# A change to a kernel

A Trainium2 kernel in Tile. Each change is traced through the code before it is run; then its result is given, and at the end why.

## The inputs

From the reference program:

~~~python
D_MODEL = 1024
BATCH = 1
SEQ = 512
DEPTH = 2
N_EVEN = (DEPTH + 1) // 2
N_ODD = DEPTH // 2
D_A = D_MODEL // 2
D_B = D_MODEL // 2
CONV_A = 31
CONV_B = 3
D_IN_EVEN = 2 * D_A + 3 * D_B
D_RNN = D_MODEL
RNN_BLOCK = 256
RNN_HEADS = D_RNN // RNN_BLOCK
CONV_C = 4
LRU_C = 8.0
N_EXPERTS = 16
N_EXPERT_GROUPS = 4
EXPERTS_PER_GROUP = N_EXPERTS // N_EXPERT_GROUPS
TOP_K = 2
D_EXPERT = D_MODEL
MOE_BLOCK = 128
LN_EPS = 1e-5
ALPHA = (2.0 * DEPTH) ** 0.25
BETA = (8.0 * DEPTH) ** -0.25
kernel_name = "hybrid_conformer_shortconv_rglru_grouped_moe_deepnorm"
_drawn_inputs = setup_inputs
def setup_inputs(seed: int = 0) -> dict:
    key = jax.random.key(seed)
    ks = jax.random.split(key, 26)
    nrm = lambda k, shape, s: jax.random.normal(k, shape, jnp.float32) * s
    a0 = jax.random.uniform(ks[19], (N_ODD, D_RNN), jnp.float32, 0.9, 0.999)
    s0 = a0 ** (1.0 / LRU_C)
    lam = jnp.log(s0) - jnp.log1p(-s0)
    return {
        "x": nrm(ks[0], (BATCH, SEQ, D_MODEL), 1.0),
        "ln1_g": 1.0 + nrm(ks[1], (DEPTH, D_MODEL), 0.02),
        "ln1_b": nrm(ks[2], (DEPTH, D_MODEL), 0.02),
        "ln2_g": 1.0 + nrm(ks[3], (DEPTH, D_MODEL), 0.02),
        "ln2_b": nrm(ks[4], (DEPTH, D_MODEL), 0.02),
        "even_w_in": nrm(ks[5], (N_EVEN, D_MODEL, D_IN_EVEN), D_MODEL ** -0.5),
        "even_a_dw": nrm(ks[6], (N_EVEN, CONV_A, D_A), CONV_A ** -0.5),
        "even_a_dw_b": nrm(ks[7], (N_EVEN, D_A), 0.02),
        "even_a_ln_g": 1.0 + nrm(ks[8], (N_EVEN, D_A), 0.02),
        "even_a_ln_b": nrm(ks[9], (N_EVEN, D_A), 0.02),
        "even_b_dw": nrm(ks[10], (N_EVEN, CONV_B, D_B), CONV_B ** -0.5),
        "even_w_out": nrm(ks[11], (N_EVEN, D_A + D_B, D_MODEL), BETA * (D_A + D_B) ** -0.5),
        "odd_w_in": nrm(ks[12], (N_ODD, D_MODEL, 2 * D_RNN), D_MODEL ** -0.5),
        "odd_c_dw": nrm(ks[13], (N_ODD, CONV_C, D_RNN), CONV_C ** -0.5),
        "odd_c_dw_b": nrm(ks[14], (N_ODD, D_RNN), 0.02),
        "odd_w_gate_a": nrm(ks[15], (N_ODD, RNN_HEADS, RNN_BLOCK, RNN_BLOCK), RNN_BLOCK ** -0.5),
        "odd_b_gate_a": nrm(ks[16], (N_ODD, RNN_HEADS, RNN_BLOCK), 0.02),
        "odd_w_gate_x": nrm(ks[17], (N_ODD, RNN_HEADS, RNN_BLOCK, RNN_BLOCK), RNN_BLOCK ** -0.5),
        "odd_b_gate_x": nrm(ks[18], (N_ODD, RNN_HEADS, RNN_BLOCK), 0.02),
        "odd_lam": lam,
        "odd_w_out": nrm(ks[20], (N_ODD, D_RNN, D_MODEL), BETA * D_RNN ** -0.5),
        "w_router": nrm(ks[21], (D_MODEL, N_EXPERTS), D_MODEL ** -0.5),
        "b_router": nrm(ks[22], (N_EXPERTS,), 0.01),
        "moe_w1": nrm(ks[23], (DEPTH, N_EXPERTS, D_MODEL, D_EXPERT), D_MODEL ** -0.5),
        "moe_w3": nrm(ks[24], (DEPTH, N_EXPERTS, D_MODEL, D_EXPERT), D_MODEL ** -0.5),
        "moe_w2": nrm(ks[25], (DEPTH, N_EXPERTS, D_EXPERT, D_MODEL), BETA * D_EXPERT ** -0.5),
    }
def setup_inputs(seed=0):
    import zlib
    import numpy as np
    out = dict(_drawn_inputs(seed))
    spreads = {}
    factors = {'even_a_ln_g': 3.03, 'even_a_ln_b': 4.335, 'odd_b_gate_a': 32.962, 'odd_b_gate_x': 8.0}
    for name, (base, spread) in spreads.items():
        noise = np.random.default_rng([zlib.crc32(name.encode()), seed]).standard_normal(out[name].shape)
        drawn = base * np.exp(spread * noise) if base else spread * noise
        out[name] = __import__('jax').numpy.asarray(drawn.astype(out[name].dtype))
    for name, factor in factors.items():
        out[name] = (out[name] * factor).astype(out[name].dtype)
    return out
~~~

## The kernel

This version passes the check below. Parts that the changes do not touch are left out, as marked.

~~~python
import math
from collections import deque
from contextlib import ExitStack
import concourse.bass as bass
import concourse.tile as tile
from concourse import mybir
from concourse.bass import ds
from concourse.masks import make_identity
from concourse._compat import with_exitstack
F32 = mybir.dt.float32
F32R = mybir.dt.float32r
BF = mybir.dt.bfloat16
I32 = mybir.dt.int32
AF = mybir.ActivationFunctionType
OP = mybir.AluOpType
AX = mybir.AxisListType
P = 128
T = 512
NT = T // P
D = 1024
KD = D // P
HALF = 512
E = 16
NG = 4
EPG = E // NG
# ... lines 26 to 33 stand in the diff
    def __init__(self, k, cap):
        self.k, self.cap = k, cap
        self.queue, self.live, self.ready = deque(), deque(), deque()
        self.lead = 0
        self.lo = k.nc.vector
    def plan(self, n, src):
        self.queue.append((n, src))
    def plan_cols(self, w, c):
        self.plan(KD, pt(w)[:, :, c * P:(c + 1) * P])
    def plan_rows(self, w, k):
        self.plan(1, pt(w)[:, k:k + 1])
    def plan_expert(self, w1, w3, w2):
        for h in range(2):
            for k in range(0, KD, 2):
                for w in (w1, w3):
                    self.plan(2, pt(w)[:, k:k + 2, h * HALF:(h + 1) * HALF])
        for k in range(KD):
            self.plan_rows(w2, k)
    def pump(self, cap=None):
        while self.queue and len(self.live) < (self.cap if cap is None else cap):
            n, src = self.queue.popleft()
            raw = self.k.V([P, n, D // n], F32, "raw")
            self.k.nc.sync.dma_start(raw, src)
            self.live.append((n, raw))
    def split(self):
# ... lines 59 to 61 left out
        wh = self.k.V([P, n, D // n], F32R, "wh")
        wl = self.k.V([P, n, D // n], F32R, "wl")
        self.k.nc.scalar.activation(wh, raw, AF.Copy)
        self.lo.tensor_tensor(wl, raw, wh.bitcast(F32), op=OP.subtract)
        self.pump()
        return wh, wl
    def get(self):
        w = self.ready.popleft() if self.ready else self.split()
        while len(self.ready) < self.lead and (self.live or self.queue):
            self.ready.append(self.split())
        return w
class Trunk:
    def __init__(self, ctx, tc, I, out, dbg=None):
        self.tc, self.nc, self.I, self.out = tc, tc.nc, I, out
        self.dbg = dbg or {}
        self.cp = ctx.enter_context(tc.tile_pool(name="consts", bufs=1))
        self.vp = ctx.enter_context(tc.tile_pool(name="vp", bufs=NV))
# ... lines 79 to 83 left out
        self.ws = Stream(self, 4)
# ... lines 85 to 87 left out
    def take(self, pool, shape, dt, s, tag):
# ... lines 89 to 91 left out
        if key not in self.kept:
            self.kept[key] = pool.tile(list(shape), dt, name=self.nm(s), tag=tag)
        return self.kept[key]
    def V(self, shape, dt=F32, s="v"):
        return self.take(self.vp, shape, dt, s, "v")
    def W(self, shape, dt=F32, s="w"):
        return self.take(self.wp, shape, dt, s, "w")
    def bank(self, shape=(P, HALF), s="b"):
        return self.take(self.pp, shape, F32, s, "b")
    def C(self, shape, dt=F32, s="c"):
        n = self.nm(s)
        return self.cp.tile(shape, dt, name=n, tag=n)
    def S(self, shape, dt=F32, s="s", bufs=3):
        return self.sp.tile(shape, dt, name=self.nm(s), tag=s, bufs=bufs)
    def hilo(self, hi, lo, src):
        self.nc.scalar.activation(hi, src, AF.Copy)
        self.nc.vector.tensor_tensor(lo, src, hi.bitcast(F32), op=OP.subtract)
    def consts(self):
# ... lines 110 to 115 stand in the diff
        nc.gpsimd.affine_select(out=self.tri, in_=self.ones, pattern=[[1, P]], compare_op=OP.is_gt,
                                fill=0.0, base=0, channel_multiplier=-1)
        it = self.C([P, P], F32)
        nc.gpsimd.iota(it, pattern=[[1, P]], base=0, channel_multiplier=0,
                       allow_small_or_imprecise_dtypes=True)
        self.iota = self.C([P, P], BF)
        nc.vector.tensor_copy(self.iota, it)
        ip = self.C([P, 1], F32)
        nc.gpsimd.iota(ip, pattern=[[0, 1]], base=0, channel_multiplier=1,
                       allow_small_or_imprecise_dtypes=True)
        self.dum = self.C([P, 2], F32)
        nc.vector.tensor_scalar(self.dum[:, 0:1], ip, float(T), None, op0=OP.add)
        nc.vector.tensor_scalar(self.dum[:, 1:2], self.dum[:, 0:1], -1.0, None, op0=OP.mult)
        self.desc = self.C([P, E], F32)
        nc.vector.tensor_scalar(self.desc, it[:, 0:E], -1.0, float(E), op0=OP.mult, op1=OP.add)
        self.aux = self.C([P, NT, E, 6], BF)
        for t in range(NT):
            nc.gpsimd.memset(self.aux[:, t, :, 0:1], float(t))
        nc.vector.tensor_copy(self.aux[:, :, :, 1:2].rearrange("p t e o -> p (t e o)"),
                              ip[:, 0:1].broadcast_to([P, NT * E]))
        nc.gpsimd.memset(self.aux[:, :, :, 2:3], 1.0)
        self.mhalf = self.C([P, 8], F32)
        nc.vector.memset(self.mhalf, -0.5)
        self.wr = self.C([P, KD, E], F32)
        nc.gpsimd.dma_start(self.wr, pt(self.I["w_router"]))
# ... lines 141 to 155 stand in the diff
            for c in range(4):
                nc.tensor.transpose(ps[:, c], src[:, (c0 + c) * P:(c0 + c + 1) * P], self.ident)
            nc.vector.tensor_copy(res[:, c0:c0 + 4, :], ps[:, :, 0:n])
        return res
    def bcast_rows(self, vec, s):
# ... lines 161 to 193 stand in the diff
        return res
    def mm3(self, ps, pairs):
        nc = self.nc
        n = len(pairs)
        for i, ((ah, al), (bh, bl)) in enumerate(pairs):
            nc.tensor.matmul(ps, ah, bh, start=(i == 0), stop=False)
            nc.tensor.matmul(ps, ah, bl, start=False, stop=False)
        for i, ((ah, al), (bh, bl)) in enumerate(pairs):
            nc.tensor.matmul(ps, al, bh, start=False, stop=(i == n - 1))
    def project_in(self, xT, w):
        wh, wl = w
        ps = self.bank()
        self.mm3(ps, [((wh[:, k], wl[:, k]), xT[k]) for k in range(KD)])
# ... lines 207 to 219 stand in the diff
                for h in range(2):
                    nc.tensor.matmul(self.po[t][h], a, w[:, 0, h * HALF:(h + 1) * HALF],
                                     start=(first and i == 0 and a is mh and w is wh),
                                     stop=(last and i == len(ks) - 1 and w is wl))
    def out_finish(self, t, x, g, b):
        nc = self.nc
        z = self.V([P, D], F32, "z")
        for h, ps in enumerate(self.po.pop(t)):
            sl = slice(h * HALF, (h + 1) * HALF)
            nc.vector.scalar_tensor_tensor(z[:, sl], x[:, sl], ALPHA, ps, op0=OP.mult, op1=OP.add)
        self.layer_norm(z, z, g, b)
        return z
    def plan_even(self):
        self.order0 = []
        for i in range(4):
# ... lines 235 to 249 stand in the diff
            acc = self.bank(s="cv")
            nc.vector.tensor_scalar(acc, av, prm[:, i, W_A + 30:W_A + 31], prm[:, i, B_A:B_A + 1],
                                    op0=OP.mult, op1=OP.add)
            yield
            for s in range(1, 31):
                nc.vector.scalar_tensor_tensor(acc[:, s:], av[:, 0:T - s], prm[:, i, 30 - s:31 - s],
                                               acc[:, s:], op0=OP.mult, op1=OP.add)
                yield
            sb = self.W([P, T], F32, "cacc")
            nc.scalar.activation(sb, acc, AF.Copy)
            self.conv[i] = sb
        def conv_g(i, av):
            acc = self.W([P, T], F32, "cacc")
            nc.scalar.activation(acc, av, AF.Identity, bias=prm[:, i, B_A:B_A + 1],
                                 scale=prm[:, i, W_A + 30:W_A + 31])
            self.conv[i] = acc
            for s in range(1, 31):
                tmp = self.W([P, T], F32, "ctmp")
                nc.scalar.activation(tmp[:, 0:T - s], av[:, 0:T - s], AF.Copy, scale=prm[:, i, 30 - s:31 - s])
                nc.gpsimd.tensor_tensor(acc[:, s:], acc[:, s:], tmp[:, 0:T - s], op=OP.add)
                yield
        def taps(n):
            while n > 0 and (active or todo):
                while todo and len(active) < 2:
                    active.append(todo.popleft())
                g = active.pop(0)
                try:
                    next(g)
                    active.append(g)
                    n -= 1
                except StopIteration:
                    pass
# ... lines 282 to 288 stand in the diff
                i = c - 4
                av = self.W([P, T], F32, "av")
                nc.scalar.activation(av, ps, AF.Sigmoid)
                nc.vector.tensor_tensor(av, av, pend.pop("val"), op=OP.mult)
                if i == 0:
                    side = conv_g(i, av)
                else:
                    todo.append(conv_v(i, av))
            elif c >= 16:
                i = c - 16
                cx = pend.pop("c")
                nc.vector.tensor_tensor(cx, cx, ps, op=OP.mult)
                y = self.W([P, T], F32, "by")
                nc.vector.tensor_scalar(y, cx, prm[:, i, W_B + 2:W_B + 3], None, op0=OP.mult)
                for s in (1, 2):
                    nc.vector.scalar_tensor_tensor(y[:, s:], cx[:, 0:T - s], prm[:, i, W_B + 2 - s:W_B + 3 - s],
# ... lines 305 to 309 left out
            else:
                i = c - 8
                y = pend.pop("y")
                nc.vector.tensor_tensor(y, y, ps, op=OP.mult)
                m = self.V([P, 2, T], F32R, "mixb")
                self.hilo(m[:, 0], m[:, 1], y)
                self.mixb[4 + i] = m
            taps(6)
            for _ in range(2):
                if side is not None and next(side, 0) == 0:
                    side = None
        while side is not None:
            if next(side, 0) == 0:
                side = None
        taps(10 ** 6)
    def even_out(self, prm, x_src, g, b):
        nc = self.nc
        G_A, BE_A = 32, 33
        nt, am = {}, {}
        def norm(t):
# ... lines 330 to 336 stand in the diff
            ps = self.bank([P, 4, P])
            for i in range(4):
                nc.tensor.transpose(ps[:, i], nt[t][:, i * P:(i + 1) * P], self.ident)
            sl = self.W([P, 4, P], F32, "sl")
            for i in range(4):
                nc.scalar.activation(sl[:, i], ps[:, i], AF.Silu,
                                     bias=prm[:, i, BE_A:BE_A + 1], scale=prm[:, i, G_A:G_A + 1])
            am[t] = self.V([P, 2, 4, P], F32R, "mixa")
            self.hilo(am[t][:, 0], am[t][:, 1], sl)
        def mix(k, t):
            if k < 4:
# ... lines 348 to 376 stand in the diff
        for c in (8, 9):
            ws.plan_cols(w_in, c)
        for hp in range(2):
            for w in (I["odd_w_gate_a"], I["odd_w_gate_x"]):
                ws.plan(4, w[0][2 * hp:2 * hp + 2].rearrange("h (k p) n -> p (h k) n", p=P))
            for c in ((10, 11, 12) if hp == 0 else (13, 14, 15)):
                ws.plan_cols(w_in, c)
        for c in range(8):
            ws.plan_cols(w_in, c)
        for k in self.korder(1):
            ws.plan_rows(I["odd_w_out"][0], k)
    def lru_scale(self, lam):
        nc, n = self.nc, KD
        t = self.C([P, 8, n])
# ... lines 391 to 395 left out
        nc.vector.reciprocal(t[:, 4], t[:, 4])
# ... lines 397 to 399 left out
        for c in range(17, 0, -2):
            nc.vector.tensor_tensor(t[:, 6], t[:, 6], t[:, 5], op=OP.mult)
            nc.vector.tensor_scalar(t[:, 6], t[:, 6], 1.0 / c, None, op0=OP.add)
        nc.vector.tensor_tensor(t[:, 6], t[:, 6], t[:, 4], op=OP.mult)
        nc.vector.tensor_scalar(t[:, 7], t[:, 0], 0.0, LRU_C / 2, op0=OP.max, op1=OP.mult)
# ... lines 405 to 489 stand in the diff
        self.acc = self.tc.dram_tile([T + P, D], F32, name=self.nm("acc"))
# ... lines 491 to 497 stand in the diff
        for h in range(2):
            ps = self.bank()
            for i in range(4):
# ... lines 501 to 507 stand in the diff
        for k in range(KD):
            nc.tensor.matmul(self.lg[:, t], xT[:, k], self.wr[:, k], start=(k == 0), stop=(k == KD - 1))
        ax = self.V([P, D], F32, "ax")
        nc.scalar.activation(ax, x1, AF.Copy, scale=ALPHA)
        nc.gpsimd.dma_start(self.acc[t * P:(t + 1) * P], ax)
    def route(self):
        nc, v = self.nc, self.nc.vector
        G4 = NT * NG
        def s(n, w=None, dt=F32):
            nm = self.nm("rt")
            return self.sp.tile([P, NT, n] if w is None else [P, n, w], dt, name=nm, tag=f"rt{n}_{w}_{dt}",
                                bufs={E: 8, 1: 8}.get(n if w is None else 0, 3))
        def b(ap, n):
            return ap.broadcast_to([P, ap.shape[1], n])
# ... lines 522 to 535 left out
        v.tensor_tensor(L, L, b(m, E), op=OP.subtract)
        th = s(E)
        nc.scalar.activation(th, L, AF.Tanh, scale=0.5)
# ... lines 539 to 546 left out
        v.tensor_tensor(pb, pb, b(sm, E), op=OP.mult)
# ... lines 548 to 554 left out
        _, sel = first_max(gs, NG)
# ... lines 556 to 566 left out
        A = s(E)
        v.tensor_tensor(A, a1, a2, op=OP.add)
        ab = s(E, None, BF)
        v.tensor_copy(ab, A)
        ps = self.bank([P, 2, NT, E], "ps")
# ... lines 572 to 584 left out
        v.tensor_tensor(a1, a1, b(m1, E), op=OP.mult)
        v.tensor_tensor(a2, a2, b(m2, E), op=OP.mult)
# ... lines 587 to 593 left out
    def extra_blocks(self):
        nc, v = self.nc, self.nc.vector
        cnt = self.S([P, 4, E], F32, "cnt", bufs=2)
# ... lines 597 to 602 left out
        ni = self.S([P, 1], I32, "ni", bufs=2)
# ... lines 604 to 606 left out
    def slots(self, cols):
        nc, v = self.nc, self.nc.vector
        n = len(cols)
        ps = self.bank([P, n, 6], "sl")
        for i, (pos, aux) in enumerate(cols):
            S = self.W([P, NT, P], BF, "S")
            for t in range(NT):
# ... lines 614 to 620 stand in the diff
        v.scalar_tensor_tensor(sc[:, 0:n, 0:1], sx[:, 0:n, 0:1], float(P), sx[:, 0:n, 1:2], op0=OP.mult, op1=OP.add)
# ... lines 622 to 630 stand in the diff
            out=xe, out_offset=None, in_=self.x1d[:, :],
            in_offset=bass.IndirectOffsetOnAxis(ap=slot[0], axis=0))
        return xe
    def expert_in(self, xe):
        nc = self.nc
        th = self.V([P, KD, P], F32R, "xeh")
        tl = self.V([P, KD, P], F32R, "xel")
        for h in range(2):
            ps = self.bank([P, 4, P])
            for i in range(4):
                k = 4 * h + i
                nc.tensor.transpose(ps[:, i], xe[:, k * P:(k + 1) * P], self.ident)
            self.hilo(th[:, 4 * h:4 * h + 4], tl[:, 4 * h:4 * h + 4], ps)
        return th, tl
    def mm_unit(self, pss, stat, w, first, last):
        nc = self.nc
        wh, wl = w
# ... lines 648 to 654 left out
    def expert(self, xeT, get, hook):
        nc = self.nc
        th, tl = xeT
        xs = [(th[:, k], tl[:, k]) for k in range(KD)]
# ... lines 659 to 672 left out
        for u in range(24):
# ... lines 674 to 681 left out
            else:
                if u == 16:
                    ys = [self.bank(s="y0"), self.bank(s="y1")]
# ... lines 685 to 691 left out
    def scatter(self, ys, slot):
        nc = self.nc
        y = self.V([P, D], F32, "y")
        for h in range(2):
            nc.scalar.activation(y[:, h * HALF:(h + 1) * HALF], ys[h], AF.Identity, scale=slot[2])
        nc.gpsimd.indirect_dma_start(
            out=self.acc[:, :], out_offset=bass.IndirectOffsetOnAxis(ap=slot[1], axis=0),
            in_=y, in_offset=None, compute_op=OP.add)
    def moe(self, layer):
        nc, tc = self.nc, self.tc
        slots, nxt = {}, {}
        def fill(es):
            for e, s in zip(es, self.slots([(self.pos[:, :, e], lambda t, e=e: self.aux[:, t, e])
                                            for e in es])):
                slots[e] = s
        fill([0])
        nxt["xe"] = self.gather(slots[0])
        fill([1, 2, 3])
        nxt[0] = self.expert_in(nxt.pop("xe"))
        self.extra_blocks()
        self.ws.cap = 24
        for e in range(E):
            if e == E - 1:
                with tc.If(self.nextra > 0):
                    it = self.S([P, 1], F32, "it", bufs=1)
                    nc.vector.memset(it, 0.0)
                    self.kept = {}
                    with tc.For_i(0, self.nextra, 1):
                        self.extra(layer, it)
                    self.kept = None
            def hook(u):
                if u == 0 and e + 1 < E:
                    nxt["xe"] = self.gather(slots[e + 1])
                if u == 4 and e % 4 == 1 and e + 3 < E:
                    fill(list(range(e + 3, e + 7)))
                if u == 13 and e + 1 < E:
# ... lines 728 to 737 stand in the diff
        g = self.S([P, 4], F32, "xg", bufs=1)
        v.tensor_scalar(f[:, 0], self.cum, it, None, op0=OP.is_le)
        v.tensor_reduce(g[:, 0:1], f[:, 0], axis=AX.X, op=OP.add)
        v.tensor_tensor(f[:, 0], f[:, 0], self.cum, op=OP.mult)
        v.tensor_reduce(g[:, 1:2], f[:, 0], axis=AX.X, op=OP.max)
        v.tensor_tensor(g[:, 2:3], g[:, 1:2], it, op=OP.subtract)
        v.tensor_scalar(g[:, 2:3], g[:, 2:3], float(P), -float(P + 1), op0=OP.mult, op1=OP.add)
        v.tensor_scalar(it, it, 1.0, None, op0=OP.add)
        ei = self.S([P, 1], I32, "xei", bufs=1)
# ... lines 747 to 749 left out
        v.tensor_scalar(f[:, 1], self.desc, g[:, 3:4], None, op0=OP.is_equal)
        t = self.S([P, NT, E], F32, "xp", bufs=1)
        v.scalar_tensor_tensor(t, self.pos, 1.0, f[:, 1:2].broadcast_to([P, NT, E]), op0=OP.add, op1=OP.mult)
        pos = self.S([P, NT], F32, "xpos", bufs=1)
# ... lines 754 to 762 left out
        slot, = self.slots([(pos, lambda t: a6[:, t])])
        xe = self.gather(slot)
        st = Stream(self, 1)
        st.lead = 0
# ... lines 767 to 769 left out
    def auxT(self):
        t = self.W([P, NT, 6, E], F32, "xat")
        for i in range(NT):
# ... lines 773 to 775 left out
def build(ctx, tc, I, out, dbg=None, stop=None):
    k = Trunk(ctx, tc, I, out, dbg)
    nc = tc.nc
    ctx.enter_context(tc.manual_schedule())
    ws = k.ws
    xt = []
    for t in range(NT):
        x = k.V([P, D], F32, "x")
        nc.sync.dma_start(x, I["x"][0][t * P:(t + 1) * P])
        xt.append(x)
    k.plan_even()
    for layer in range(2):
        for e in range(E):
            ws.plan_expert(I["moe_w1"][layer][e], I["moe_w3"][layer][e], I["moe_w2"][layer][e])
# ... lines 790 to 852 stand in the diff
        'moe_w1', 'moe_w3', 'moe_w2']
_OUT = ((1, 512, 1024), 'float32')
def kernel(**inputs):
    import numpy as _np
    import concourse.bacc as _bacc
# ... lines 858 to 862 left out
    for name in _INS:
        a = _np.ascontiguousarray(inputs[name])
        arrays[f"in_{name}_dram"] = a
        aps[name] = nc.dram_tensor(f"in_{name}_dram", a.shape, _mybir.dt.from_np(a.dtype), kind="ExternalInput").ap()
    shape, dtype = _OUT
    out = nc.dram_tensor("out_0_dram", shape, _mybir.dt.from_np(_np.dtype(dtype)), kind="ExternalOutput").ap()
# ... lines 869 to 872 left out
~~~

## The check

Each version is built for the chip and then run in the instruction-level simulator with its race detector on. The run must end, and the outputs must be finite and agree with the reference within bounds. A version can fail by a data race, a semaphore race, a deadlock, NaN or inf, wrong values, a read of memory that it has not written, or a refusal by the build. The simulator fills memory that was never written with NaN and refuses most reads of bytes that still belong to an earlier tile. Tile gives a tile its slot at its first write; tiles of one tag take their slots in the order in which the code first writes them, while other ready work may be reordered; a deadlock over slots is found when the kernel is built.

## Change 1, to the kernel above

~~~diff
--- before.py
+++ after.py
@@ -26,8 +26,8 @@
 EPS = 1e-5
 ALPHA = 4.0 ** 0.25
 LRU_C = 8.0
-NV = 42
-NW = 12
+NV = 39
+NW = 18
 def pt(ap, p=P):
     return ap.rearrange("(k p) n -> p k n", p=p)
 class Stream:
@@ -110,6 +110,8 @@
         nc = self.nc
         self.ident = self.C([P, P])
         make_identity(nc, self.ident)
+        self.identr = self.C([P, P], F32R)
+        nc.vector.tensor_copy(self.identr, self.ident)
         self.ones = self.C([P, P], BF)
         nc.vector.memset(self.ones, 1.0)
         self.tri = self.C([P, P], BF)
@@ -141,15 +143,16 @@
         self.br = self.C([P, E], F32)
         br = self.I["b_router"]
         nc.gpsimd.dma_start(self.br, bass.AP(tensor=br.tensor, offset=br.offset, ap=[[0, P], [1, E]]))
-    def channel_params(self, rows, width):
-        nc = self.nc
-        n = sum(r.shape[0] for r in rows)
+    def param_rows(self, rows, width, q):
         src = self.V([P, 1024], F32, "prow")
-        nc.gpsimd.memset(src, 0.0)
+        self.nc.vector.memset(src[:, 0:width], 0.0)
         o = 0
         for r in rows:
-            nc.gpsimd.dma_start(src[o:o + r.shape[0], 0:width], r)
+            q.dma_start(src[o:o + r.shape[0], 0:width], r)
             o += r.shape[0]
+        return src, width, o
+    def channel_params(self, src, width, n):
+        nc = self.nc
         res = self.C([P, width // P, n])
         for c0 in range(0, width // P, 4):
             ps = self.bank([P, 4, P], "pp")
@@ -161,33 +164,33 @@
         t = self.V([P, D], F32, s)
         self.nc.gpsimd.dma_start(t, bass.AP(tensor=vec.tensor, offset=vec.offset, ap=[[0, P], [1, D]]))
         return t
-    def stats(self, src, width):
+    def stats(self, parts):
         nc = self.nc
         st = self.S([P, 2, 6], F32, "bst")
-        n = width // HALF
-        for h in range(n):
-            nc.vector.bn_stats(st[:, h], src[:, h * HALF:(h + 1) * HALF])
-        mv = self.S([P, 4], F32, "mv")
-        nc.vector.bn_aggr(mv[:, 0:2], st[:, 0:n])
+        for h, q in enumerate(parts):
+            nc.vector.bn_stats(st[:, h], q)
+        mv = self.S([P, 5], F32, "mv", bufs=4)
+        nc.vector.bn_aggr(mv[:, 0:2], st[:, 0:len(parts)])
         nc.vector.tensor_scalar(mv[:, 2:3], mv[:, 1:2], EPS, None, op0=OP.add)
         nc.gpsimd.tensor_tensor(mv[:, 3:4], mv[:, 2:3], self.mhalf[:, 0:1], op=OP.pow)
         return mv
+    def halves(self, z):
+        return [z[:, h * HALF:(h + 1) * HALF] for h in range(2)]
     def layer_norm(self, o, z, g, b):
         nc = self.nc
-        mv = self.stats(z, D)
+        mv = self.stats(self.halves(z))
         nc.vector.scalar_tensor_tensor(o, z, mv[:, 0:1], g, op0=OP.subtract, op1=OP.mult)
         nc.vector.scalar_tensor_tensor(o, o, mv[:, 3:4], b, op0=OP.mult, op1=OP.add)
-    def transpose_in(self, xt, gb=None):
-        nc = self.nc
+    def turn_in(self, pss, x, t):
+        for k in range(KD):
+            self.nc.tensor.transpose(pss[k][:, t * P:(t + 1) * P], x[:, k * P:(k + 1) * P], self.ident)
+    def split_in(self, pss, gb=None):
         res = []
-        for k in range(KD):
+        for k, ps in enumerate(pss):
             th = self.V([P, 2, T], F32R, "xT")
-            ps = self.bank()
-            for t in range(NT):
-                nc.tensor.transpose(ps[:, t * P:(t + 1) * P], xt[t][:, k * P:(k + 1) * P], self.ident)
             if gb is not None:
                 v = self.W([P, T], F32, "xv")
-                nc.scalar.activation(v, ps, AF.Identity, bias=gb[:, k, 1:2], scale=gb[:, k, 0:1])
+                self.nc.scalar.activation(v, ps, AF.Identity, bias=gb[:, k, 1:2], scale=gb[:, k, 0:1])
                 ps = v
             self.hilo(th[:, 0], th[:, 1], ps)
             res.append((th[:, 0], th[:, 1]))
@@ -207,13 +210,16 @@
         return ps
     def out_begin(self, korder):
         self.wo, self.wo_left, self.po = {}, list(korder), {}
+    def out_weights(self, n):
+        for _ in range(min(n, len(self.wo_left))):
+            self.wo[self.wo_left.pop(0)] = self.ws.get()
     def out_part(self, t, ks, mix, first, last):
         nc = self.nc
         if first:
             self.po[t] = [self.bank(), self.bank()]
         for i, k in enumerate(ks):
             while k not in self.wo:
-                self.wo[self.wo_left.pop(0)] = self.ws.get()
+                self.out_weights(1)
             mh, ml = mix(k, t)
             wh, wl = self.wo[k]
             for a, w in ((mh, wh), (ml, wh), (mh, wl)):
@@ -235,15 +241,18 @@
             self.order0 += [i, 4 + i]
         for i in range(4):
             self.order0 += [12 + i, 16 + i, 8 + i]
-        for c in self.order0:
+        ks = self.korder(0)
+        for idx, c in enumerate(self.order0):
             self.ws.plan_cols(self.I["even_w_in"][0], c)
-        for k in self.korder(0):
-            self.ws.plan_rows(self.I["even_w_out"][0], k)
+            if idx >= 16:
+                for _ in range(2):
+                    self.ws.plan_rows(self.I["even_w_out"][0], ks.pop(0))
     def korder(self, layer):
         return list(range(KD)) if layer else [4, 5, 6, 7, 0, 1, 2, 3]
     def conv_mixer(self, xT, prm):
-        nc = self.nc
+        nc, ws = self.nc, self.ws
         W_A, B_A, W_B = 0, 31, 34
+        self.out_begin(self.korder(0))
         self.mixb, self.conv = {}, {}
         todo, active = deque(), []
         def conv_v(i, av):
@@ -282,7 +291,12 @@
         side = None
         pend = {}
         for idx, c in enumerate(self.order0):
-            ps = self.project_in(xT, self.ws.get())
+            ws.lo = nc.vector if idx < 3 else nc.gpsimd
+            if idx == 14:
+                ws.cap = 6
+            ps = self.project_in(xT, ws.get())
+            if idx >= 16:
+                self.out_weights(2)
             if c < 4:
                 pend["val"] = ps
             elif c < 8:
@@ -330,7 +344,7 @@
             ps = self.bank()
             for i in range(4):
                 nc.tensor.transpose(ps[:, i * P:(i + 1) * P], self.conv[i][:, t * P:(t + 1) * P], self.ident)
-            mv = self.stats(ps, HALF)
+            mv = self.stats([ps])
             nt[t] = self.W([P, HALF], F32, "nt")
             nc.vector.tensor_scalar(nt[t], ps, mv[:, 0:1], mv[:, 3:4], op0=OP.subtract, op1=OP.mult)
         def back(t):
@@ -348,29 +362,33 @@
                 return am[t][:, 0, k], am[t][:, 1, k]
             return tuple(self.mixb[k][:, j, t * P:(t + 1) * P] for j in range(2))
         A, B = [0, 1, 2, 3], [4, 5, 6, 7]
-        self.out_begin(self.korder(0))
+        x1 = {}
+        def finish(t):
+            x1[t] = self.out_finish(t, x_src(t), g, b)
+        self.out_part(0, B, mix, True, False)
+        self.out_part(1, B, mix, True, False)
         norm(0)
         norm(1)
-        self.out_part(0, B, mix, True, False)
+        self.out_part(2, B, mix, True, False)
         back(0)
         norm(2)
-        self.out_part(1, B, mix, True, False)
         back(1)
         norm(3)
+        self.out_part(0, A, mix, False, True)
         back(2)
-        self.out_part(0, A, mix, False, True)
-        x0 = self.out_finish(0, x_src(0), g, b)
+        finish(0)
         back(3)
         self.out_part(1, A, mix, False, True)
-        x1 = self.out_finish(1, x_src(1), g, b)
-        self.router_tile(0, x0)
-        self.out_part(2, B + A, mix, True, True)
-        x2 = self.out_finish(2, x_src(2), g, b)
-        self.router_tile(1, x1)
-        self.out_part(3, B + A, mix, True, True)
-        x3 = self.out_finish(3, x_src(3), g, b)
-        self.router_tile(2, x2)
-        self.router_tile(3, x3)
+        finish(1)
+        self.out_part(2, A, mix, False, True)
+        self.router_tile(0, x1.pop(0))
+        finish(2)
+        self.out_part(3, B, mix, True, False)
+        self.router_tile(1, x1.pop(1))
+        self.out_part(3, A, mix, False, True)
+        self.router_tile(2, x1.pop(2))
+        finish(3)
+        self.router_tile(3, x1.pop(3), True)
     def plan_odd(self):
         I, ws = self.I, self.ws
         w_in = I["odd_w_in"][0]
@@ -405,85 +423,101 @@
         nc.vector.scalar_tensor_tensor(t[:, 7], t[:, 6], LRU_C, t[:, 7], op0=OP.mult, op1=OP.add)
         return t[:, 7]
     def rglru_mixer(self, xT, prm, lsc):
-        nc = self.nc
+        nc, ws, v = self.nc, self.ws, self.nc.vector
         W_C, B_C, B_GA, B_GX = 0, 4, 5, 6
         hs, self.mixo = {}, {}
         xc, xch = {}, {}
         wg = {}
-        def gate_weights(hp):
-            wg[hp] = (self.ws.get(), self.ws.get())
+        work = deque()
+        def recurrence(h, tp, sq, t1):
+            hv = self.V([P, 2, T], F32, "hv")
+            for i in range(2):
+                aa = self.W([P, T], F32, "aa")
+                v.tensor_scalar(tp[i], tp[i], 1.0, None, op0=OP.add)
+                v.reciprocal(tp[i], tp[i])
+                yield 3.7
+                v.tensor_scalar(aa, tp[i], 2.0, -1.0, op0=OP.mult, op1=OP.add)
+                v.tensor_tensor(tp[i], tp[i], sq[i], op=OP.mult)
+                v.tensor_tensor(t1[i], t1[i], tp[i], op=OP.mult)
+                yield 1.6
+                v.tensor_tensor_scan(hv[:, i], aa, t1[i], 0.0, op0=OP.mult, op1=OP.add)
+                hs[2 * h + i] = hv[:, i]
+                yield 1.1
+        def spend(budget, until=None):
+            while work and (until not in hs if until is not None else budget > 0):
+                c = next(work[0], None)
+                if c is None:
+                    work.popleft()
+                else:
+                    budget -= c
         def gates(h):
-            js = (2 * h, 2 * h + 1)
-            tp, t1 = {}, {}
-            for j in js:
-                for w, dst, bias in ((wg[h // 2][0], tp, B_GA), (wg[h // 2][1], t1, B_GX)):
+            tp, sq, t1 = [], [], []
+            for i in range(2):
+                j = 2 * h + i
+                got = []
+                for w, bias in ((wg[h // 2][0], B_GA), (wg[h // 2][1], B_GX)):
                     wh, wl = w
-                    c0, k0 = (j % 2) * P, 2 * (h % 2)
+                    c0, k0 = i * P, 2 * (h % 2)
                     ps = self.bank()
-                    self.mm3(ps, [((wh[:, k0 + i, c0:c0 + P], wl[:, k0 + i, c0:c0 + P]), xch[2 * h + i])
-                                  for i in range(2)])
+                    self.mm3(ps, [((wh[:, k0 + q, c0:c0 + P], wl[:, k0 + q, c0:c0 + P]), xch[2 * h + q])
+                                  for q in range(2)])
                     s = self.W([P, T], F32, "gt")
                     nc.scalar.activation(s, ps, AF.Sigmoid, bias=prm[:, j, bias:bias + 1])
-                    dst[j] = s
-                nc.scalar.activation(tp[j], tp[j], AF.Tanh, scale=lsc[:, j:j + 1])
-                nc.gpsimd.tensor_tensor(t1[j], t1[j], xc.pop(j), op=OP.mult)
-            rr, aa = {}, {}
-            for j in js:
-                rr[j] = self.W([P, T], F32, "rr")
-                nc.vector.tensor_scalar(rr[j], tp[j], 1.0, None, op0=OP.add)
-                nc.vector.reciprocal(rr[j], rr[j])
-                aa[j] = self.W([P, T], F32, "aa")
-                nc.vector.tensor_scalar(aa[j], rr[j], 2.0, -1.0, op0=OP.mult, op1=OP.add)
-            for j in js:
-                nc.scalar.activation(tp[j], tp[j], AF.Sqrt, scale=4.0)
-            hv = self.V([P, 2, T], F32, "hv")
-            for j in js:
-                nc.vector.tensor_tensor(rr[j], rr[j], tp[j], op=OP.mult)
-                nc.vector.tensor_tensor(t1[j], t1[j], rr[j], op=OP.mult)
-                nc.vector.tensor_tensor_scan(hv[:, j % 2], aa[j], t1[j], 0.0, op0=OP.mult, op1=OP.add)
-                hs[j] = hv[:, j % 2]
+                    got.append(s)
+                nc.scalar.activation(got[0], got[0], AF.Tanh, scale=lsc[:, j:j + 1])
+                nc.gpsimd.tensor_tensor(got[1], got[1], xc.pop(j), op=OP.mult)
+                tp.append(got[0])
+                t1.append(got[1])
+            for i in range(2):
+                s = self.W([P, T], F32, "sq")
+                nc.scalar.activation(s, tp[i], AF.Sqrt, scale=4.0)
+                sq.append(s)
+            work.append(recurrence(h, tp, sq, t1))
         for idx, c in enumerate(list(range(8, 16)) + list(range(8))):
-            if c == 10:
-                gate_weights(0)
-            if c == 13:
-                gate_weights(1)
-            ps = self.project_in(xT, self.ws.get())
+            if c in (10, 13):
+                wg[len(wg)] = (ws.get(), ws.get())
+            ps = self.project_in(xT, ws.get())
             if c >= 8:
                 j = c - 8
-                v = self.W([P, T], F32, "xc")
-                nc.vector.tensor_scalar(v, ps, prm[:, j, W_C + 3:W_C + 4], prm[:, j, B_C:B_C + 1],
-                                        op0=OP.mult, op1=OP.add)
+                x = self.W([P, T], F32, "xc")
+                v.tensor_scalar(x, ps, prm[:, j, W_C + 3:W_C + 4], prm[:, j, B_C:B_C + 1],
+                                op0=OP.mult, op1=OP.add)
                 for s in range(1, 4):
-                    nc.vector.scalar_tensor_tensor(v[:, s:], ps[:, 0:T - s], prm[:, j, W_C + 3 - s:W_C + 4 - s],
-                                                   v[:, s:], op0=OP.mult, op1=OP.add)
-                xc[j] = v
+                    v.scalar_tensor_tensor(x[:, s:], ps[:, 0:T - s], prm[:, j, W_C + 3 - s:W_C + 4 - s],
+                                           x[:, s:], op0=OP.mult, op1=OP.add)
+                xc[j] = x
                 m = self.V([P, 2, T], F32R, "xch")
-                self.hilo(m[:, 0], m[:, 1], v)
+                self.hilo(m[:, 0], m[:, 1], x)
                 xch[j] = (m[:, 0], m[:, 1])
-                if j >= 2 and j % 2 == 0:
+                spend(4.0)
+                if j >= 3 and j % 2 == 1:
                     gates(j // 2 - 1)
             else:
                 if c == 0:
                     gates(3)
-                    self.ws.cap = 14
+                    wg.clear()
+                    ws.cap = 8
+                    self.out_begin(self.korder(1))
                 y = self.W([P, T], F32, "gy")
                 nc.scalar.activation(y, ps, AF.Gelu_apprx_tanh)
-                nc.vector.tensor_tensor(y, y, hs[c], op=OP.mult)
+                spend(0, until=c)
+                v.tensor_tensor(y, y, hs[c], op=OP.mult)
                 m = self.V([P, 2, T], F32R, "mixo")
                 self.hilo(m[:, 0], m[:, 1], y)
                 self.mixo[c] = m
+                spend(3.0)
     def odd_out(self, x_src, g, b):
         def mix(k, t):
             return tuple(self.mixo[k][:, j, t * P:(t + 1) * P] for j in range(2))
         ks = self.korder(1)
-        self.out_begin(ks)
         x1 = {}
         for t in range(NT):
-            self.out_part(t, ks, mix, True, True)
-            x1[t] = self.out_finish(t, x_src(t), g, b)
+            self.out_part(t, ks[:6], mix, True, False)
             if t:
                 self.router_tile(t - 1, x1.pop(t - 1))
-        self.router_tile(NT - 1, x1.pop(NT - 1))
+            self.out_part(t, ks[6:], mix, False, True)
+            x1[t] = self.out_finish(t, x_src(t), g, b)
+        self.router_tile(NT - 1, x1.pop(NT - 1), True)
     def router_begin(self):
         self.lg = self.bank([P, NT, E], "lg")
         self.x1d = self.tc.dram_tile([T, D], F32, name=self.nm("x1d"))
@@ -491,7 +525,7 @@
         z = self.V([P, D], F32, "zero")
         self.nc.gpsimd.memset(z, 0.0)
         self.nc.gpsimd.dma_start(self.acc[T:T + P], z)
-    def router_tile(self, t, x1):
+    def router_tile(self, t, x1, last=False):
         nc = self.nc
         nc.gpsimd.dma_start(self.x1d[t * P:(t + 1) * P], x1)
         xT = self.V([P, KD, P], F32, "x1T")
@@ -501,7 +535,7 @@
                 k = 4 * h + i
                 nc.tensor.transpose(ps[:, i * P:(i + 1) * P], x1[:, k * P:(k + 1) * P], self.ident)
             o = xT[:, 4 * h:4 * h + 4].rearrange("p k n -> p (k n)")
-            if h:
+            if h and last:
                 nc.vector.tensor_copy(o, ps)
             else:
                 nc.scalar.activation(o, ps, AF.Copy)
@@ -614,7 +648,7 @@
                 v.tensor_scalar(S[:, t], self.iota, pos[:, t:t + 1], None, op0=OP.is_equal)
             for t in range(NT):
                 nc.tensor.matmul(ps[:, i], S[:, t], aux(t), start=(t == 0), stop=(t == NT - 1))
-        sc = self.S([P, 4, 8], F32, "sc", bufs=8)
+        sc = self.S([P, 4, 3], F32, "sc", bufs=8)
         sx = self.S([P, 4, 6], F32, "sx")
         ii = self.S([P, 2, 4], I32, "ii", bufs=8)
         v.tensor_copy(sx[:, 0:n], ps)
@@ -622,9 +656,10 @@
         v.scalar_tensor_tensor(sc[:, 0:n, 0:1], sx[:, 0:n, 2:3], self.dum[:, 1:2], sc[:, 0:n, 0:1],
                                op0=OP.mult, op1=OP.add)
         v.tensor_scalar(ii[:, 0, 0:n], sc[:, 0:n, 0], self.dum[:, 0:1], float(T - 1), op0=OP.add, op1=OP.min)
-        v.tensor_scalar(ii[:, 1, 0:n], sc[:, 0:n, 0], self.dum[:, 0:1], None, op0=OP.add)
+        v.tensor_scalar(sc[:, 0:n, 2], sc[:, 0:n, 0], self.dum[:, 0:1], None, op0=OP.add)
+        v.tensor_copy(ii[:, 1, 0:n], sc[:, 0:n, 2])
         v.tensor_reduce(sc[:, 0:n, 1], sx[:, 0:n, 3:6], axis=AX.X, op=OP.add)
-        return [(ii[:, 0, i:i + 1], ii[:, 1, i:i + 1], sc[:, i, 1:2]) for i in range(n)]
+        return [(ii[:, 0, i:i + 1], ii[:, 1, i:i + 1], sc[:, i, 1:2], sc[:, i, 2:3]) for i in range(n)]
     def gather(self, slot):
         xe = self.V([P, D], F32, "xe")
         self.nc.gpsimd.indirect_dma_start(
@@ -728,10 +763,56 @@
                     nxt[e + 1] = self.expert_in(nxt.pop("xe"))
                 if e == E - 2 and u == 0:
                     self.ws.cap = 8
-                if e == E - 1 and u == 20:
-                    self.ws.lead = 0
+                if e == E - 1:
+                    if u == 2:
+                        self.base_begin(slots[e][3])
+                    if 10 <= u < 14:
+                        self.base_split(u - 10)
+                    if u == 20:
+                        self.ws.lead = 0
             ys = self.expert(nxt.pop(e), self.ws.get, hook)
-            self.scatter(ys, slots.pop(e))
+            if e < E - 1:
+                self.scatter(ys, slots.pop(e))
+        yh = self.V([P, 2, HALF], F32R, "yh")
+        yl = self.V([P, 2, HALF], F32R, "yl")
+        gate = slots[E - 1][2]
+        for t in range(NT - 1):
+            self.base_mm(t)
+        for h in range(2):
+            nc.scalar.activation(yh[:, h], ys[h], AF.Copy, scale=gate)
+            nc.vector.scalar_tensor_tensor(yl[:, h], ys[h], gate, yh[:, h].bitcast(F32),
+                                           op0=OP.mult, op1=OP.subtract)
+        self.yhl = (yh, yl)
+    def base_begin(self, tok):
+        nc = self.nc
+        self.bz, self.bs, self.bp = [], {}, {}
+        for t in range(NT):
+            z = self.V([P, D], F32, "az")
+            nc.gpsimd.dma_start(z, self.acc[t * P:(t + 1) * P])
+            self.bz.append(z)
+        it = self.W([P, T], F32, "it")
+        nc.gpsimd.iota(it, pattern=[[1, T]], base=0, channel_multiplier=0, allow_small_or_imprecise_dtypes=True)
+        self.place = self.W([P, T], F32R, "place")
+        nc.vector.tensor_scalar(self.place, it, tok, None, op0=OP.is_equal)
+    def base_split(self, t):
+        z = self.bz[t]
+        h, l = self.V([P, D], F32R, "azh"), self.V([P, D], F32R, "azl")
+        self.hilo(h, l, z)
+        self.bs[t] = (h, l)
+        self.bz[t] = None
+    def base_mm(self, t):
+        self.bp[t] = [self.bank(), self.bank()]
+        for h, ps in enumerate(self.bp[t]):
+            for i, q in enumerate(self.bs[t]):
+                self.nc.tensor.matmul(ps, self.identr, q[:, h * HALF:(h + 1) * HALF], start=(i == 0), stop=False)
+    def total(self, t):
+        if t not in self.bp:
+            self.base_mm(t)
+        pss = self.bp.pop(t)
+        for h, ps in enumerate(pss):
+            for i, q in enumerate(self.yhl):
+                self.nc.tensor.matmul(ps, self.place[:, t * P:(t + 1) * P], q[:, h], start=False, stop=(i == 1))
+        return pss
     def extra(self, layer, it):
         nc, v, I = self.nc, self.nc.vector, self.I
         f = self.S([P, 4, E], F32, "xf", bufs=1)
@@ -790,63 +871,85 @@
         if layer == 0:
             k.plan_odd()
     ws.pump(4)
+    rows0 = k.param_rows([I["even_a_dw"][0], I["even_a_dw_b"], I["even_a_ln_g"], I["even_a_ln_b"],
+                          I["even_b_dw"][0]], 512, nc.scalar)
     k.consts()
-    prm = k.channel_params([I["even_a_dw"][0], I["even_a_dw_b"], I["even_a_ln_g"], I["even_a_ln_b"],
-                            I["even_b_dw"][0]], 512)
-    ws.cap, ws.lead, ws.lo = 16, 2, nc.gpsimd
-    xT = k.transpose_in(xt)
+    pss = [k.bank() for _ in range(KD)]
+    for t in range(NT):
+        k.turn_in(pss, xt[t], t)
     xt = None
-    prm1 = k.channel_params([I["odd_c_dw"][0], I["odd_c_dw_b"], I["odd_b_gate_a"].rearrange("o h n -> o (h n)"),
-                             I["odd_b_gate_x"].rearrange("o h n -> o (h n)"), I["odd_lam"],
-                             I["ln2_g"][0:1], I["ln2_b"][0:1]], 1024)
+    xT = k.split_in(pss)
+    prm = k.channel_params(*rows0)
+    rows1 = k.param_rows([I["odd_c_dw"][0], I["odd_c_dw_b"], I["odd_b_gate_a"].rearrange("o h n -> o (h n)"),
+                          I["odd_b_gate_x"].rearrange("o h n -> o (h n)"), I["odd_lam"],
+                          I["ln2_g"][0:1], I["ln2_b"][0:1]], 1024, nc.gpsimd)
+    g1 = k.bcast_rows(I["ln1_g"][0], "g1")
+    b1 = k.bcast_rows(I["ln1_b"][0], "b1")
+    k.router_begin()
+    ws.cap, ws.lead = 14, 2
+    k.conv_mixer(xT, prm)
+    xT = None
+    ws.lo = nc.vector
+    prm1 = k.channel_params(*rows1)
     lsc = k.lru_scale(prm1[:, :, 7])
-    for layer in range(2):
-        if layer == 0:
-            k.conv_mixer(xT, prm)
-            def x_src(t):
-                x = k.V([P, D], F32, "xr")
-                nc.scalar.dma_start(x, I["x"][0][t * P:(t + 1) * P])
-                return x
-        else:
-            k.rglru_mixer(xT, prm1, lsc)
-            def x_src(t):
-                x = k.V([P, D], F32, "xr")
-                nc.scalar.dma_start(x, x2d[t * P:(t + 1) * P])
-                return x
-        xT = None
-        ws.cap = 8
-        g1 = k.bcast_rows(I["ln1_g"][layer], "g1")
-        b1 = k.bcast_rows(I["ln1_b"][layer], "b1")
-        k.router_begin()
-        if layer == 0:
-            k.even_out(prm, x_src, g1, b1)
-        else:
-            k.odd_out(x_src, g1, b1)
-        g1 = b1 = None
-        ws.cap, ws.lo = 26, nc.vector
-        ws.pump()
-        k.route()
-        k.moe(layer)
-        g2 = k.bcast_rows(I["ln2_g"][layer], "g2")
-        b2 = k.bcast_rows(I["ln2_b"][layer], "b2")
-        xs = []
-        if layer == 0:
-            x2d = tc.dram_tile([T, D], F32, name="x2d")
-        for t in range(NT):
-            z = k.V([P, D], F32, "z2")
-            nc.sync.dma_start(z, k.acc[t * P:(t + 1) * P])
-            xs.append(z)
-        for t in range(NT):
-            z = xs[t]
-            k.layer_norm(z, z, g2, b2)
-            if layer == 0:
-                nc.gpsimd.dma_start(x2d[t * P:(t + 1) * P], z)
-            else:
-                nc.scalar.dma_start(out[0][t * P:(t + 1) * P], z)
-        if layer == 0:
-            ws.lead = 2
-            xT = k.transpose_in(xs)
-            xs = None
+    def x_src(t):
+        x = k.V([P, D], F32, "xr")
+        nc.scalar.dma_start(x, I["x"][0][t * P:(t + 1) * P])
+        return x
+    k.even_out(prm, x_src, g1, b1)
+    g1 = b1 = None
+    ws.cap = 24
+    ws.pump()
+    k.route()
+    k.moe(0)
+    x2d = tc.dram_tile([T, D], F32, name="x2d")
+    ns = []
+    for t in range(NT):
+        pss = k.total(t)
+        mv = k.stats(pss)
+        nc.vector.scalar_tensor_tensor(mv[:, 4:5], mv[:, 0:1], -1.0, mv[:, 3:4], op0=OP.mult, op1=OP.mult)
+        n = k.V([P, D], F32, "n2")
+        for q, ps in zip(k.halves(n), pss):
+            nc.scalar.activation(q, ps, AF.Identity, bias=mv[:, 4:5], scale=mv[:, 3:4])
+        ns.append(n)
+    pss = [k.bank() for _ in range(KD)]
+    for t in range(NT):
+        k.turn_in(pss, ns[t], t)
+        nc.gpsimd.dma_start(x2d[t * P:(t + 1) * P], ns[t])
+    ns = None
+    ws.lead = 2
+    xT = k.split_in(pss, prm1[:, :, 8:10])
+    g2 = k.bcast_rows(I["ln2_g"][0], "g2")
+    b2 = k.bcast_rows(I["ln2_b"][0], "b2")
+    g1 = k.bcast_rows(I["ln1_g"][1], "g1")
+    b1 = k.bcast_rows(I["ln1_b"][1], "b1")
+    k.router_begin()
+    ws.lo, ws.cap = nc.gpsimd, 5
+    k.rglru_mixer(xT, prm1, lsc)
+    xT = None
+    ws.lo = nc.vector
+    def x_src(t):
+        x = k.V([P, D], F32, "xr")
+        nc.scalar.dma_start(x, x2d[t * P:(t + 1) * P])
+        nc.gpsimd.tensor_tensor(x, x, g2, op=OP.mult)
+        nc.gpsimd.tensor_tensor(x, x, b2, op=OP.add)
+        return x
+    k.odd_out(x_src, g1, b1)
+    g1 = b1 = g2 = b2 = None
+    ws.cap = 24
+    ws.pump()
+    k.route()
+    k.moe(1)
+    g2 = k.bcast_rows(I["ln2_g"][1], "g2")
+    b2 = k.bcast_rows(I["ln2_b"][1], "b2")
+    for t in range(NT):
+        pss = k.total(t)
+        mv = k.stats(pss)
+        z = k.V([P, D], F32, "z2")
+        for h, q in enumerate(k.halves(z)):
+            nc.vector.scalar_tensor_tensor(q, pss[h], mv[:, 0:1], k.halves(g2)[h], op0=OP.subtract, op1=OP.mult)
+        nc.vector.scalar_tensor_tensor(z, z, mv[:, 3:4], b2, op0=OP.mult, op1=OP.add)
+        nc.sync.dma_start(out[0][t * P:(t + 1) * P], z)
 _INS = ['x', 'ln1_g', 'ln1_b', 'ln2_g', 'ln2_b', 'even_w_in', 'even_a_dw', 'even_a_dw_b', 'even_a_ln_g',
         'even_a_ln_b', 'even_b_dw', 'even_w_out', 'odd_w_in', 'odd_c_dw', 'odd_c_dw_b', 'odd_w_gate_a',
         'odd_b_gate_a', 'odd_w_gate_x', 'odd_b_gate_x', 'odd_lam', 'odd_w_out', 'w_router', 'b_router',
~~~

### Trace

1. The diff, hunk by hunk.
 - `NV` 42→39, `NW` 12→18: slots of pools `vp` and `wp`.
 - `identr`, an F32R const [128,128].
 - `channel_params` is split into `param_rows` (V tile "prow", DMA on a chosen queue) and the transposing part.
 - `stats(parts)`: "mv" becomes 5 wide with 4 bufs. `turn_in`/`split_in` hold 8 banks at once.
 - `out_weights`: fetches output weights early into `self.wo`.
 - `plan_even`/`conv_mixer`: two output rows are planned and fetched per index from 16 on; cap becomes 6 at index 14.
 - `even_out`: reordered output groups over PSUM banks.
 - `rglru_mixer`: recurrence becomes a generator queue; cap 8 at `c == 0`.
 - `odd_out`: out_part is cut at six rows.
 - `router_tile(last)`; `slots` gains an F32 token column in "sc", now 3 wide.
 - `moe`: the last expert is added by matmul through `place`, `identr`, `yh`, `yl`.
 - `build`: straight-line; router_begin, g1, b1 move earlier; g2, b2 now live through layer 1's mixer.

2. SBUF total. A V tile is 4096 B and a W tile 2048 B per partition. Before: 42·4+12·2 = 192 KiB. After: 39·4+18·2 = 192 KiB. `identr` adds 512 B, "sc" goes from 8·128 B to 8·48 B unpadded. Growth is negligible.

3. Param rows. Does the transpose read unwritten columns? `src[:, 0:width]` is zeroed and then read only for `c0+c < width//P`. Rows1 gives n = 4+1+1+1+1+1+1 = 10, so `prm1[:, :, 8:10]` is ln2_g, ln2_b, matching `scale=gb[:, k, 0:1]`, `bias=gb[:, k, 1:2]`. Written and correctly named.

4. PSUM in the start and `even_out`. `turn_in` takes 8 banks, and `split_in` reads them before "pp" is written. In `even_out`, out_part(0,B), (1,B), (2,B) hold 6 banks; norm or back adds one, giving 7; `finish(0)` returns two before anything larger. `lg` takes its bank only at its first matmul, in router_tile. At most 8 are needed.

5. PSUM at the last expert. `ys` holds 2, `base_mm` for t = 0..2 holds 6, total 8. The fourth pair comes in `total(3)`, after `yh`/`yl` have read `ys`. Each pair has its own banks, with `start=(i == 0)` on the base and `start=False` later; the Trainium skill's PSUM page says a first matmul clears bits over its own 2 KiB bank and written quadrants only, so groups in separate banks do not disturb each other.

6. Token column. For a valid slot sc col 0 is token − (T+p), and col 2 adds `dum`, giving the token; for an empty slot it is T+p ≥ 512, which `iota` 0..511 never equals, so `place` is zero there. Operand types mirror existing uses. `base_begin` reads `acc` after the scatter of expert 14 and the extra loop in code order, which Tile tracks.

7. V slots in `conv_mixer`, limit 39. At index 19 when the column is fetched: xT 8, rows1 1, g1/b1 2, mixb 3, wo 6·2 = 12, current 2, ready 4, live 6: 38. After that projection xT has no reader, so 8 slots return before rows 7 and 8 are split. Does a Python reference keep a tile? Releases depend on accessors, so no.

8. V slots in `even_out`: g1/b1 2, mixb 4, wo 16, ready 4, live 6 = 32. Adding am2, am3, z0, xr, z1 gives 37 at finish(1). It fits.

9. V slots in `rglru_mixer`. Base: xT 8 plus g1, b1, g2, b2 4 = 12. At c = 13: live 5, ready 4, current 2, both gate weight pairs 8, xch 4, hv 1: 36. At c = 7: live 8, ready 4, current 2, mixo 8, hv 1: 35. Both fit.

10. V slots in `odd_out`. At entry `ws.cap` is 8 (from `c == 0`) and `ws.lead` is 2; nothing between alters them, and the queue still has layer 1's experts. The gets of c = 1..7 fill live to 8. Ready holds k0 and k1.
 - `out_part(0, ks[:6])`: six gets; the sixth pops k5 and splits k7. Held: g1, b1, g2, b2 4; mixo 8; wo 12; ready (k6, k7) 4; live 8: 36.
 - `out_part(0, ks[6:])`, first get: pops k6, splits expert piece x1 (wh, wl: 38), its raw returns, `pump` adds one: 38.
 - Second get: pops k7, and `while len(self.ready) < self.lead` splits x2. Held: 4 + mixo 8 + wo 16 + x1 2 + eight raws including x2's = 38. `wh` takes the 39th slot. `wl` needs a 40th.

11. Can any of the 39 return first? The raw of x2 is read by `self.lo.tensor_tensor(wl, raw, ...)`, the blocked write itself. x1 and the other raws are used only in layer 1's experts, after `odd_out`. `mixo` and `wo` are read for t = 1, 2, 3 as well. g2 and b2 are read by `x_src(0)`, whose "xr" is a V tile first written after `wl`, so it queues behind it; g1, b1 are read later still in `layer_norm`.
 Could reordered matmuls finish all four t first? Between t = 1's banks and t = 2's banks in code stand `router_tile(0)`'s banks, of the same tag, and these need z of t = 0, which needs a V slot. So t = 2 and 3 cannot begin and `mixo`/`wo` stay. The cycle closes.

12. Does the former version's count show the difference? There g2/b2 were loaded after `moe`, and layer 1 used cap 8: 2+8+16+4+8 = 38 of 42. The change adds two long-lived rows and removes three slots. Lines 59 to 61 of `split` are left out, but `wh`, `wl`, `pump` order and the raw read are printed.

13. In `moe` with cap 24: live 24, ready 4, current 2 = 30, leaving 9 for xe and hidden tiles; parts of `expert` are left out, so that count stays open, and it is not needed.

14. Weighing: arithmetic, PSUM groups and the new read of `acc` hold up. The certain fault on every schedule is the V pool in `odd_out`, 40 slots wanted of 39, with every holder waiting on code behind the blocked `wl`. A slot deadlock, found when the kernel is built, is the forecast.

Verdict before the run: it deadlocks (chance of passing: 5 in 100).

### Result

The version deadlocked.

~~~text
DeadlockException: Deadlock detected!
Tile wl2074_8949 (needed by I-8951, InstTensorTensor from kernel.py::65) is waiting for a slot of tag 'v' of pool 'vp' (bufs=39); all of that tag's slots are held by b11879_7974, b21877_7970, g11878_7972, g21876_7968, mixo1998_8560, mixo2009_8611, mixo2016_8655, mixo2024_8700, mixo2031_8744, mixo2037_8785, mixo2043_8822, mixo2049_8859, raw2046_8829, raw2054_8868, raw2057_8880, raw2060_8892, raw2063_8904, raw2066_8916, raw2069_8928, raw2072_8940, wh2038_8788, wh2044_8825, wh2052_8864, wh2055_8876, wh2058_8888, wh2061_8900, wh2064_8912, wh2067_8924, wh2070_8936, wh2073_8948, wl2039_8789, wl2045_ [cut]
If the tiles on a line above must be live at the same time, raise bufs= for their tag or give some of them another tag.
  line 972, in kernel: with _tile.TileContext(nc) as tc:
~~~

## Trying a fix

Steps 10 and 11 found this fault: wl2074_8949 is the `wl` of piece x2, wh2073_8948 its `wh`, raw2072_8940 its raw. All eight raws, eight mixo and g2, b2, g1, b1 head the 39 holders; the list is cut at wl2045.

~~~diff
--- before.py
+++ after.py
@@ -935,4 +935,5 @@
         nc.gpsimd.tensor_tensor(x, x, b2, op=OP.add)
         return x
+    ws.cap = 4
     k.odd_out(x_src, g1, b1)
     g1 = b1 = g2 = b2 = None
~~~

The eight gets drain `live` from 8 to 4, so the blocked `wl` is the 36th slot. Rows, `mixo`, `wo`, ready pairs and raws then hold 4 + 8 + 16 + 4 + 4 = 36; "xr" with "z", or "z" with "x1T", makes 38 of 39. Nothing in the mixer changes, and cap 24 returns afterwards. The remaining risk is a fault behind this one in layer 1's `moe` or the closing totals, whose layer 0 twins share the same code. Chance of passing: 80 in 100.

The patched version passed the check.

The pass confirms that the lower cap frees the slots `odd_out` needs; it was not run on a chip. The patch cures the fault by giving up read-ahead: four raws instead of eight. The note before the patch names the wrong raw. By its number raw2072_8940 is the newest, pumped after the split of x1; as the weights are used in planned order, x2's raw is the oldest of the eight, raw2046_8829. The count is unchanged. The forecast also leaves out "ax": beside "z" and "x1T" it can bring the count to 39, which still fits, and "x1T" can return without it. Setting `ws.lead = 0` before `odd_out` and 2 after it would also fit by count; it is untested.

## Why change 1 failed

The rule that decides is stated with the check: slots go out at first write, in code order within a tag. A blocked `wl` therefore stops every later tile of tag "v", including those whose readers would free the holders. At the same get the old kernel held only 38 of its 42 slots, because it loaded `g2` and `b2` only after `moe`. That was not its peak: "xr" and the "z" tiles of two values of `t` then brought it to 41, with "x1T" and "ax" still to come, and it still fitted.

On a chip. The build stops while the instructions are being ordered, so no program exists and nothing reaches a chip.

The trace in hindsight. The forecast was right, by the right cause. Steps 10, 11 and 12 decided it and hold.

Step 7 is false where it says "before rows 7 and 8 are split". Fetching the column at index 19 pops it and refills `ready` to two, so rows 7 and 8 are already split and are the 4 `ready` slots inside its 38; what is split next is expert pieces. The 38 of 39 stands.

Step 13 left its count open because lines of `expert` are not printed; the patched version, unchanged there, passed.

To carry over. When a change shrinks a pool or makes rows live longer, recount the shared tag at the last prefetch get: long-lived rows and activations, held weights, the `lead` pairs (both tiles of the split in progress are the last of them), and the live raw tiles, which may still exceed a `cap` that was just lowered. Then add the tiles first written after that get while these are held, here "xr", "z", "x1T" and "ax".
